# A change to a kernel

A Trainium2 kernel in raw Bass. Each change is traced through the code before it is run; then its result is given, and at the end why.

## The inputs

From the reference program:

~~~python
D_MODEL = 1024
BATCH = 1
SEQ = 128
DEPTH = 2
DEC_BATCH = 1
DEC_SEQ = 512
PAST_LEN = 128
GRID_W = 64
D_SSM = 1024
HEAD_DIM_SSM = 64
N_HEADS_SSM = D_SSM // HEAD_DIM_SSM
N_GROUPS_SSM = 4
D_STATE = 128
D_CONV = 5
SSD_CHUNK = 128
CONV_DIM = D_SSM + 2 * N_GROUPS_SSM * D_STATE
D_GMLP = 1024
N_GROUPS_GMLP = 8
GMLP_GROUP_DIM = D_GMLP // N_GROUPS_GMLP
GMLP_CHUNK = 128
IN_SIZES = (CONV_DIM, D_SSM, 2 * N_HEADS_SSM, D_GMLP, D_GMLP, D_GMLP, D_MODEL, D_MODEL)
D_IN = CONV_DIM + D_SSM + 2 * N_HEADS_SSM + 3 * D_GMLP + 2 * D_MODEL
EPS = 1e-6
kernel_name = 'hybrid_ssd_gmlp_diffusion_step'
_drawn_inputs = setup_inputs
def setup_inputs(seed: int = 0) -> dict:
    key = jax.random.key(seed)
    ks = jax.random.split(key, 24)
    nrm = jax.random.normal
    f32 = jnp.float32
    dt_lo = CONV_DIM + D_SSM
    dt_hi = dt_lo + 2 * N_HEADS_SSM
    w_in = nrm(ks[5], (DEPTH, D_MODEL, D_IN), f32) * D_MODEL ** -0.5
    w_in = w_in.at[:, :, dt_lo:dt_hi].multiply(0.1)
    dt_init = jnp.exp(jax.random.uniform(ks[8], (DEPTH, 2, N_HEADS_SSM), f32,
                                         np.log(1e-3), np.log(1e-1)))
    dt_bias = dt_init + jnp.log(-jnp.expm1(-dt_init))
    return {
        'x_prompt': nrm(ks[0], (BATCH, SEQ, D_MODEL), f32),
        'x_sample': nrm(ks[1], (DEC_BATCH, DEC_SEQ, D_MODEL), f32),
        'state_ssm': 0.5 * nrm(ks[2], (DEC_BATCH, DEPTH, 2, N_HEADS_SSM, HEAD_DIM_SSM, D_STATE), f32),
        'c': nrm(ks[3], (DEC_BATCH, D_MODEL), f32),
        'c_ctx': nrm(ks[4], (D_MODEL,), f32),
        'w_ada': nrm(ks[6], (DEPTH, D_MODEL, 3 * D_MODEL), f32) * 0.5 * D_MODEL ** -0.5,
        'b_ada': 0.01 * nrm(ks[7], (DEPTH, 3 * D_MODEL), f32),
        'norm_w': 1.0 + 0.1 * nrm(ks[9], (DEPTH, D_MODEL), f32),
        'w_in': w_in,
        'conv_w': nrm(ks[10], (DEPTH, D_CONV, CONV_DIM), f32) * D_CONV ** -0.5,
        'conv_b': 0.01 * nrm(ks[11], (DEPTH, CONV_DIM), f32),
        'dt_bias': dt_bias,
        'a_log': jnp.log(jax.random.uniform(ks[12], (DEPTH, 2, N_HEADS_SSM), f32, 1.0, 16.0)),
        'd_skip': 1.0 + 0.1 * nrm(ks[13], (DEPTH, N_HEADS_SSM), f32),
        'ssm_norm_w': 1.0 + 0.1 * nrm(ks[14], (DEPTH, D_SSM), f32),
        'w_out_m': nrm(ks[15], (DEPTH, D_SSM, D_MODEL), f32) * D_SSM ** -0.5,
        'sgu_ln_w': 1.0 + 0.1 * nrm(ks[16], (DEPTH, D_GMLP), f32),
        'sgu_ln_b': 0.1 * nrm(ks[17], (DEPTH, D_GMLP), f32),
        'w_sp': nrm(ks[18], (DEPTH, N_GROUPS_GMLP, GMLP_CHUNK, GMLP_CHUNK), f32) * GMLP_CHUNK ** -0.5,
        'b_sp': 1.0 + 0.1 * nrm(ks[19], (DEPTH, N_GROUPS_GMLP, GMLP_CHUNK), f32),
        'w_out_g': nrm(ks[20], (DEPTH, D_GMLP, D_MODEL), f32) * D_GMLP ** -0.5,
        'w_out': nrm(ks[21], (DEPTH, D_MODEL, D_MODEL), f32) * D_MODEL ** -0.5,
        'final_norm_w': 1.0 + 0.1 * nrm(ks[22], (D_MODEL,), f32),
    }
def setup_inputs(seed=0):
    import zlib
    import numpy as np
    out = dict(_drawn_inputs(seed))
    spreads = {}
    factors = {'conv_b': 2.886,
     'd_skip': 12.576,
     'sgu_ln_w': 5.518,
     'sgu_ln_b': 4.897,
     'b_sp': 5.325,
     'ssm_norm_w': 2.768}
    for name, (base, spread) in spreads.items():
        noise = np.random.default_rng([zlib.crc32(name.encode()), seed]).standard_normal(out[name].shape)
        drawn = base * np.exp(spread * noise) if base else spread * noise
        out[name] = __import__('jax').numpy.asarray(drawn.astype(out[name].dtype))
    for name, factor in factors.items():
        out[name] = (out[name] * factor).astype(out[name].dtype)
    return out
~~~

## The kernel

This version passes the check below. Parts that the changes do not touch are left out, as marked.

~~~python
from contextlib import ExitStack
import concourse.bass as bass
from concourse import mybir
P = 128
DEPTH, DM = 2, 1024
KC = DM // P
CTX, LAT = 128, 512
TOK = CTX + LAT
HALF = TOK // 2
GW, GH = 64, LAT // 64
NCH = TOK // P
NH, HD, NG = 16, 64, 4
HPG = NH // NG
GC = HPG * HD
TAPS = 5
PAD = TAPS // 2
CW = CTX + PAD + LAT
LAT0 = CTX + PAD
RAW = CW + 2 * PAD
PITCH = (RAW + 7) // 8 * 8
NCONV = 16
EPS = 1e-6
N_TILES = 1 + NCONV + 8 + 16 + 8 + 32 + 8
# ... lines 24 to 29 stand in the diff
    if p in V_AT:
        return 17 + V_AT.index(p)
    if p >= T_OUT or p < T_G:
# ... lines 33 to 45 left out
NU = len(A_UNITS)
# ... lines 47 to 59 left out
def tp_no(what, n):
    return TPS.index((what, n)) + 1
# ... lines 62 to 68 stand in the diff
JOB_AT = [{T_M + 2: 1, T_M + 6: 2, T_M + 10: 3, T_M + 14: 4, T_OUT + 1: 5, T_OUT + 5: 6}, {T_M + 6: 7, T_M + 10: 8}]
def ada_step(L, p):
# ... lines 71 to 89 left out
        self.eng, self.sem, self.n = eng, sem, 0
# ... lines 91 to 94 left out
    def wait(self, n=None):
        self.eng.wait_ge(self.sem, self.n if n is None else n)
    def link(self, ins):
        self.mark(ins)
        self.wait()
def build(nc, xT, wts, wada, cT, bada, normw, finalw, ssmw, convw, dtb, alog, dskip, lnw, lnb,
# ... lines 101 to 104 left out
    def region(nbytes):
        at = pos[0]
        pos[0] += (nbytes + 31) // 32 * 32
        assert pos[0] <= nc.sbuf_usable_end, pos[0]
        return at
    def place(name, shape, at, dt=F32):
        return nc.alloc_sbuf_tensor_at(name, shape, dt, offset=at)
    def new(name, shape, dt=F32):
        n = 4
        for s in shape[1:]:
            n *= s
# ... lines 116 to 122 stand in the diff
    r_v = region(ACTB)
    v_tok = place("v_tok", [P, KC, NCH, P], r_v)
# ... lines 125 to 131 stand in the diff
    r_r = region(ACTB)
    mh_hi = place("mh_hi", [P, KC, TOK], r_r, F32R)
    r_x = region(ACTB)
    x_tok = place("x_tok", [P, NCH, DM], r_x)
    xr = place("xr", [P, KC, TOK], r_x)
# ... lines 137 to 142 stand in the diff
    cv = place("cv", [P, 2, PITCH], r_t + 8 * PITCH)
    cvt = place("cvt", [P, PITCH], r_t + 16 * PITCH)
# ... lines 145 to 158 left out
    c_buf = [place(f"c_buf{i}", [P, TOK], r_c + i * TOK * 4) for i in range(5)]
    xw = place("xw", [P, 2, 2, HPG, HD], r_c + 2 * TOK * 4)
    bt = place("bt", [P, 2, P], r_c + 2 * TOK * 4 + 4096)
    dtx = place("dtx", [P, 4, NCH, 32], r_c + TOK * 4)
# ... lines 163 to 168 left out
    tm = place("tm", [P, NCH, 64], r_a1)
# ... lines 170 to 174 left out
    ssq = place("ssq", [P, TOK], r_cum)
# ... lines 176 to 178 left out
    ones = new("ones", [P, P])
    c_sb = new("c_sb", [P, KC, 2])
    sc = new("sc", [P, 2, KC, 2])
    mods = new("mods", [P, DEPTH * 3, 2, KC])
    amul = new("amul", [P, DEPTH, 2, KC])
    bada_sb = new("bada_sb", [P, DEPTH * 3, KC])
    normw_sb = new("normw_sb", [P, DEPTH, KC])
# ... lines 186 to 188 left out
    dtb_sb = new("dtb_sb", [32, DEPTH])
# ... lines 190 to 196 left out
    rv = new("rv", [P, NCH, 1])
    rst = new("rst", [P, 2, NCH])
    eps_sb = new("eps_sb", [P, 1])
# ... lines 200 to 205 stand in the diff
        return ctx.enter_context(nc.semaphore(name))
    w_landed = [sem("w_landed0"), sem("w_landed1")]
    w_split, tile_done, w_go = sem("w_split"), sem("tile_done"), sem("w_go")
    acc_free = [sem("acc_free0"), sem("acc_free1")]
    consts_in, consts_made, x_in = sem("consts_in"), sem("consts_made"), sem("x_in")
    x_stored, out_done, wsp_in = sem("x_stored"), sem("out_done"), sem("wsp_in")
    st_in, st_stored = sem("st_in"), sem("st_stored")
    ada_in = [sem("ada_in0"), sem("ada_in1")]
    ada_used, ada_mm = sem("ada_used"), sem("ada_mm")
    pre_in = [sem(f"pre_in{i}") for i in range(2 * NF)]
    row_mm, row_out, job_read = sem("row_mm"), sem("row_out"), sem("job_read")
    c_in, ct_ready, sc_ready = sem("c_in"), sem("ct_ready"), sem("sc_ready")
    sq_ready, sq_used, ssq_ready, stat_ready = sem("sq_ready"), sem("sq_used"), sem("ssq_ready"), sem("stat_ready")
    root_ready, rstd_ready, rbc_ready = sem("root_ready"), sem("rstd_ready"), sem("rbc_ready")
    hpre_ready, hhi_ready, h_ready = sem("hpre_ready"), sem("hhi_ready"), sem("h_ready")
    dte_arg, dte_ready = sem("dte_arg"), sem("dte_ready")
    dtu_ready, dtl_ready = sem("dtu_ready"), sem("dtl_ready")
    ea_ready, diag_ready, ea_mm = sem("ea_ready"), sem("diag_ready"), sem("ea_mm")
    tmT_ready, tm_ready, cum_mm = sem("tmT_ready"), sem("tm_ready"), sem("cum_mm")
    cum_stored, cum_in = sem("cum_stored"), [sem("cum_in0"), sem("cum_in1")]
    cumT_mm, cum_ready, ex_arg, ex_ready = sem("cumT_mm"), sem("cum_ready"), sem("ex_arg"), sem("ex_ready")
    pads_ready, cv_ready, cvt_ready, conv_done = sem("pads_ready"), sem("cv_ready"), sem("cvt_ready"), sem("conv_done")
    tp_ready, tp_out, ln_ready = sem("tp_ready"), sem("tp_out"), sem("ln_ready")
    bt_mm, bt_ready, xw_ready, s_mm, s_out = sem("bt_mm"), sem("bt_ready"), sem("xw_ready"), sem("s_mm"), sem("s_out")
    scan_done, vvar, vroot = sem("scan_done"), sem("vvar"), sem("vroot")
    fbg_ready, t_ready, d_ready, e_ready = sem("fbg_ready"), sem("t_ready"), sem("d_ready"), sem("e_ready")
    gm_ready, gb_ready = sem("gm_ready"), sem("gb_ready")
    m_ready, y_out, y_ready = sem("m_ready"), sem("y_out"), sem("y_ready")
    zt_ready = sem("zt_ready")
    pbb_mm, pbb_ready, sp_mm, sp_used = sem("pbb_mm"), sem("pbb_ready"), sem("sp_mm"), sem("sp_used")
# ... lines 236 to 241 stand in the diff
    def ada_first(n):
        return ada_pre[:, n, :, :] if n < 4 * NF - 1 else ada_st[:, 0, :, :]
    def acc_of(t):
        return acc[t % 2]
    def f(ap):
        return ap.bitcast(F32)
    def chunk_off(c):
# ... lines 249 to 254 stand in the diff
        return buf[:, 0:TOK].rearrange("p (b n) -> p b n", b=2)
    block = ctx.enter_context(nc.Block())
    @block.sync
    def _(sp):
        def weight(t, slot):
            src = wts[t // N_TILES * N_TILES + weight_at(t % N_TILES), :, :]
            sp.dma_start(w_st[:, slot, :], src).then_inc(w_landed[slot], 16)
        def ada(n):
            if n >= 2:
                sp.wait_ge(ada_used, 4 + n - 1)
            L, q, hf = JOBS_LATER[n // 4]
            sp.dma_start(ada_st[:, n % 2, :, :], wada[L, q, hf, n % 4, :, :, :]).then_inc(ada_in[n % 2], 16)
# ... lines 267 to 305 left out
    def _(pool):
        own = Chain(pool, s_pool)
# ... lines 308 to 312 left out
        for d in range(2):
            nc.gpsimd.affine_select(out=tri[:, d, :], in_=tri[:, d, :], compare_op=ALU.is_ge, fill=0.0,
                                    base=-d, pattern=[[1, P]], channel_multiplier=-1)
        nc.gpsimd.affine_select(out=maskb[:, :], in_=maskb[:, :], compare_op=ALU.is_ge, fill=0.0,
                                base=0, pattern=[[-1, P]], channel_multiplier=1)
        nc.gpsimd.affine_select(out=ident[:, :], in_=ident[:, :], compare_op=ALU.not_equal, fill=1.0,
                                base=0, pattern=[[-1, P]], channel_multiplier=1).then_inc(consts_made, 1)
        def split(slot, landed, done):
            pool.wait_ge(w_landed[slot], landed)
            if done is not None:
                pool.wait_ge(tile_done, done)
                pool.sem_inc(w_go, 1)
            nc.gpsimd.tensor_copy(w_hi[:, slot, :], w_st[:, slot, :]).then_inc(s_pool, 1)
        def split_lo(slot, n):
            pool.wait_ge(s_pool, n)
# ... lines 328 to 336 stand in the diff
                split_lo(slot, 2 * i + (base + slot + 1))
# ... lines 338 to 344 stand in the diff
            a, s = acc_of(t), t % 2
            for k in range(KC):
                cols = slice(k * P, (k + 1) * P)
                for n, (w, x) in enumerate(((w_hi, hi), (w_lo, hi), (w_hi, lo))):
# ... lines 349 to 355 stand in the diff
                for at, hook in hooks:
                    if at == k + 1:
                        hook()
        def job_mm(n):
            pe.wait_ge(ada_used, 4 * (n + 1))
            pe.wait_ge(job_read, DVE_FIRST if n == 0 else NF + n - 1)
# ... lines 362 to 377 left out
        def first_tp(n):
            pe.wait_ge(row_out, n + 1)
            if n > 0:
                pe.wait_ge(job_read, n if n < DVE_FIRST else n + 1)
# ... lines 382 to 385 left out
        def stat_mm(n):
            pe.wait_ge(ssq_ready, n + 1)
# ... lines 388 to 393 stand in the diff
                last = mm(xcols((X[0], X[1]), c), rst[:, 1, c:c + 1].broadcast_to([P, P]), ident[:, :],
                          start=True, stop=True)
            last.then_inc(rbc_ready, 1)
        def transposes(src, n):
            if n > 1:
                pe.wait_ge(tp_out, n - 1)
            for c in range(NCH):
# ... lines 401 to 407 stand in the diff
            last.then_inc(tmT_ready, 1)
            if L == 0:
                pe.wait_ge(diag_ready, 1)
                mm(X[3][:, 0:32 * DEPTH], ones[0:32, :], ea_diag[:, :, :].rearrange("p l h -> p (l h)"),
                   start=True, stop=True).then_inc(ea_mm, 1)
# ... lines 413 to 505 left out
        stat_bc(0)
        first_mm(2)
        job_mm(0)
# ... lines 509 to 517 stand in the diff
                transposes(lambda c: xo[:, j % 2, chunk_off(c):chunk_off(c) + P], 16 * L + tp_no("x", j))
            def v_transposes(j):
                evacuated(pe, T0 + V_AT[j])
                transposes(lambda c: c_buf[j % 2][:, P * c:P * (c + 1)], 16 * L + tp_no("v", j))
            def stand(what, n):
                return lambda: {"a": lambda: a_burst(L, n), "x": lambda: x_transposes(n),
                                "v": lambda: v_transposes(n), "pbb": lambda: pbb_products(L),
# ... lines 525 to 534 stand in the diff
                tile(T0 + p, *h, hooks=within(p))
                tile(T0 + p + 1, yg_hi, yg_lo, ready=(yghi_ready, yg_ready, L) if j == 0 else None,
                     hooks=within(p + 1))
# ... lines 538 to 540 left out
            for j in range(8):
                p = T_M + 2 * j
                tile(T0 + p, *h)
                if j == 0:
                    stat_mm(2 * L + 1)
                if p in JOB_AT[L]:
                    job_mm(JOB_AT[L][p])
# ... lines 548 to 557 stand in the diff
        own = Chain(act, s_act)
        A = nc.scalar.activation
        def free(t, ins):
            ins.then_inc(acc_free[t % 2], 1)
        def pieces(a, dst_ctx, dst_lat, L, parts=P):
            n0 = (HALF - CTX) // GW
            if L % 2 == 0:
                lat = dst_lat.rearrange("p (r w) -> p r w", w=GW)
            else:
                lat = dst_lat.rearrange("p (w r) -> p r w", r=GH)
            return [(dst_ctx, a[0:parts, 0, 0:CTX]),
# ... lines 569 to 583 stand in the diff
            A(dst[:, 1:NCH, :], X[0][:, :].rearrange("p (c n) -> p c n", n=P), ACT.Copy)
            A(dst[:, 0, :], X[1][:, 0:P], ACT.Copy).then_inc(tp_out, 1)
        act.wait_ge(c_in, 16)
        A(sc[:, 0, :, :], c_sb[:, :, :], ACT.Tanh, scale=0.5).then_inc(ct_ready, 1)
        def row_copy(n):
# ... lines 589 to 591 left out
            A(ada_row[:, n % 2, :], acc[n % 2][0:2, 0, :], ACT.Copy).then_inc(row_out, 1)
        row_copy(0)
        act.wait_ge(x_in, 16)
        for k in range(KC):
# ... lines 596 to 622 stand in the diff
                    n = NU * L + a
                    act.wait_ge(s_mm, n)
                    cols = slice(g * GC, (g + 1) * GC)
                    if c == 0:
                        if g > 0 or L > 0:
                            act.wait_ge(st_stored, 32 * (NG * L + g))
                        A(ctx_st[:, :], X[3][:, :], ACT.Copy).then_inc(s_out, 1)
# ... lines 630 to 651 left out
            def conv_tanh(i):
                n = NCONV * L + i
                act.wait_ge(cv_ready, n + 1)
                if n > 0:
                    act.wait_ge(conv_done, n)
                A(cvt[:, 0:CW], cv[:, i % 2, 0:CW], ACT.Tanh).then_inc(cvt_ready, 1)
            def copies(p):
                for k, what, n in stands(p):
                    if what == "x":
                        x_copy(n)
                    elif what == "v":
                        v_copy(n)
                    elif what == "a":
# ... lines 665 to 671 stand in the diff
                        act.wait_ge(tmT_ready, L + 1)
                    elif j == 1:
                        act.wait_ge(tm_ready, L + 1)
# ... lines 675 to 693 stand in the diff
                            .then_inc(cum_stored, 16)
                    act.wait_ge(ex_arg, L + 1)
                    A(ex[:, :, :, :], ex[:, :, :, :], ACT.Exp).then_inc(ex_ready, 1)
                if i == 9:
                    act.dma_start(lnb_sb[:, :], lnb[L:L + 1, :].rearrange("l (k p) -> p (l k)", p=P),
# ... lines 699 to 707 stand in the diff
            def load_cum(b):
# ... lines 709 to 780 left out
            for j in range(8):
# ... lines 782 to 787 left out
                if j == 0:
                    root(2 * L + 1)
                    act.wait_ge(rbc_ready, 2 * L + 2)
                    A(c_buf[2][:, CTX:TOK], X[0][:, :], ACT.Copy, scale=0.5)
                    A(c_buf[2][:, 0:CTX], X[1][:, 0:P], ACT.Copy, scale=0.5).then_inc(ry_ready, 1)
                else:
                    merge_hi(j - 1)
            merge_hi(KC - 1)
# ... lines 796 to 802 stand in the diff
    @block.vector
    def _(dve):
        own = Chain(dve, s_dve)
        TT, STT, TS = nc.vector.tensor_tensor, nc.vector.scalar_tensor_tensor, nc.vector.tensor_scalar
        def free(t, ins):
            ins.then_inc(acc_free[t % 2], 1)
        def per_head(ap, w):
            return ap.unsqueeze(2).broadcast_to([P, ap.shape[1], w])
        def ada(n):
            job, part = n // 4, n % 4
            if job == 0:
                src = ada_first(4 * DVE_FIRST + n)
                dve.wait_ge(pre_in[(4 * DVE_FIRST + n) // 2], 32)
            else:
                src = ada_st[:, n % 2, :, :]
                dve.wait_ge(ada_in[n % 2], 16 * ((n - 4) // 2 + 1))
            if part == 0 and job >= 2:
                dve.wait_ge(ada_mm, DVE_FIRST + 1 if job == 2 else NF + job - 2)
            if part > 0:
                dve.wait_ge(ada_used, n)
            for kk in range(2):
                k = 2 * part + kk
                for v in range(2):
                    o, w, s = ada_acc[job % 2][:, v, :], src[:, kk, :], sc[:, 1, k, v:v + 1]
                    ins = TS(o, w, s, None, ALU.mult) if k == 0 else \
                        STT(out=o, in0=w, scalar=s, in1=o, op0=ALU.mult, op1=ALU.add)
                    if kk == 1 and v == 1:
                        ins.then_inc(ada_used, 1)
                    else:
                        own.mark(ins)
                if kk == 0:
                    own.wait()
        def job_out(n):
            L, q, hf = (JOBS_FIRST + JOBS_LATER)[n]
            dve.wait_ge(ada_mm, n + 1)
            cols = slice(4 * hf, 4 * hf + 4)
            total = X[2][:, 0:8].rearrange("p (v j) -> p v j", v=2)
            if n == DVE_FIRST or n >= NF:
                total = job_sum[:, :, :]
                for v in range(2):
                    last = nc.vector.tensor_reduce(total[:, v, :], X[2 + v][:, :].rearrange("p (j n) -> p j n", n=P),
                                                   AXX, ALU.add)
                own.link(last)
            TT(mods[:, 3 * L + q, :, cols], total,
# ... lines 847 to 862 stand in the diff
            dve.wait_ge(root_ready, n + 1)
            nc.vector.reciprocal(rst[:, 1, :], rst[:, 0, :]).then_inc(rstd_ready, 1)
        dve.wait_ge(ct_ready, 1)
        own.link(STT(out=sc[:, 1, :, :], in0=sc[:, 0, :, :], scalar=1.0, in1=c_sb[:, :, :], op0=ALU.add, op1=ALU.mult))
        TS(sc[:, 1, :, :], sc[:, 1, :, :], 0.5, None, ALU.mult).then_inc(sc_ready, 1)
        dve.wait_ge(consts_in, 16 * 9)
        dve.wait_ge(consts_made, 1)
# ... lines 870 to 926 stand in the diff
            def decay_args():
# ... lines 928 to 960 left out
            if L == 0:
                dve.wait_ge(ea_ready, 1)
                for d in range(DEPTH):
                    last = TS(ea_diag[:, d, :], ident[0:32, 0:32], ea[:, d:d + 1], None, ALU.mult)
# ... lines 965 to 974 stand in the diff
                for tap in (0, 1, 3, 4):
                    ins = STT(out=o, in0=r[:, tap:tap + CW], scalar=w[:, tap:tap + 1], in1=o,
                              op0=ALU.mult, op1=ALU.add)
                    if tap < 4:
# ... lines 979 to 984 stand in the diff
                else:
                    dst = xo[:, i % 2, 0:CW]
                    if i >= 10:
# ... lines 988 to 997 stand in the diff
            def scan(n):
# ... lines 999 to 1002 left out
                if n >= 2:
                    own.wait()
# ... lines 1005 to 1160 left out
            def merge_lo(k):
                dve.wait_ge(mhi_ready, 8 * L + k + 1)
                TT(mh_lo[:, k, :], mg[:, k, :], f(mh_hi[:, k, :]), ALU.subtract).then_inc(mh_ready, 1)
            rstd(2 * L + 1)
            for j in range(8):
# ... lines 1166 to 1172 left out
                dve.wait_ge(tile_done, t + 2)
# ... lines 1174 to 1178 left out
                STT(out=mg[:, j, :], in0=mga[:, j, :], scalar=0.5, in1=mg[:, j, :],
                    op0=ALU.mult, op1=ALU.add).then_inc(mg_ready, 1)
                if p in JOB_AT[L]:
# ... lines 1182 to 1189 stand in the diff
                dve.wait_ge(tile_done, t + 1)
                n0 = HALF
                for v, cols, src in ((0, slice(0, CTX), acc_of(t)[:, 0, 0:CTX]),
                                     (1, slice(CTX, n0), acc_of(t)[:, 0, CTX:HALF]),
                                     (1, slice(n0, TOK), acc_of(t)[:, 1, 0:HALF])):
# ... lines 1195 to 1206 stand in the diff
            for cols, r in ((slice(0, CTX), X[1][:, 0:CTX]), (slice(CTX, TOK), X[0][:, 0:LAT])):
                last = STT(out=xr[:, k, cols], in0=xr[:, k, cols], scalar=finalw_sb[:, k:k + 1], in1=r,
# ... lines 1209 to 1211 left out
def kernel(**inputs):
# ... lines 1213 to 1218 left out
        L, _, n = w.shape
# ... lines 1220 to 1254 left out
    st = nc.dram_tensor("st", (DEPTH, 2, P, DM), F32, kind="ExternalOutput").ap()
# ... lines 1256 to 1260 left out
    new = np.asarray(r.results[0]["st"]).transpose(0, 1, 3, 2).reshape(1, DEPTH, 2, NH, HD, P)
    return (np.ascontiguousarray(y[None, :CTX]), np.ascontiguousarray(y[None, CTX:]), np.ascontiguousarray(new))
~~~

## The check

Each version is built for the chip and then run in the instruction-level simulator with its race detector on. The run must end, and the outputs must be finite and agree with the reference within bounds. A version can fail by a data race, a semaphore race, a deadlock, NaN or inf, wrong values, a read of memory that it has not written, or a refusal by the build. The simulator fills memory that was never written with NaN and refuses most reads of bytes that still belong to an earlier tile.

## Change 1, to the kernel above

~~~diff
--- before.py
+++ after.py
@@ -24,6 +24,7 @@
 CONV_AT = tuple(p for p in range(1, 25) if p % 3)
 V_AT = tuple(range(3, 25, 3))
 T_UZ, T_G, T_ZM, T_M, T_OUT = 25, 41, 57, 65, 81
+RAWT = 3
 def weight_at(p):
     if p in CONV_AT:
         return 1 + CONV_AT.index(p)
@@ -62,7 +63,7 @@
 JOBS_FIRST = [(0, q, h) for q in (1, 0) for h in (0, 1)]
 NF = len(JOBS_FIRST)
 DVE_FIRST = 2
-JOBS_LATER = [(0, 2, 0), (0, 2, 1)] + [(1, q, h) for q in range(3) for h in (0, 1)]
+JOBS_LATER = [(0, 2, 0), (0, 2, 1)] + [(1, q, h) for q in (1, 0, 2) for h in (0, 1)]
 ADA_AT = [[T_ZM + 2 * n + 2 for n in range(4)] + [T_M + n + 1 for n in range(16)] + [T_OUT + n + 1 for n in range(4)],
           [T_M + n + 1 for n in range(8)]]
 ADA_BASE = (0, 24)
@@ -116,7 +117,9 @@
         return place(name, shape, region(n), dt)
     ACTB = KC * TOK * 4
     h_hi = new("h_hi", [P, KC, TOK], F32R)
-    h_lo = new("h_lo", [P, KC, TOK], F32R)
+    r_hl = region(ACTB)
+    h_lo = place("h_lo", [P, KC, TOK], r_hl, F32R)
+    h_pre = place("h_pre", [P, KC, TOK], r_hl)
     w_st = new("w_st", [P, 2, KC * P])
     w_hi = new("w_hi", [P, 2, KC * P], F32R)
     w_lo = new("w_lo", [P, 2, KC * P], F32R)
@@ -125,7 +128,8 @@
     yg_hi = place("yg_hi", [P, KC, TOK], r_v, F32R)
     mg = place("mg", [P, KC, TOK], r_v)
     mh_lo = place("mh_lo", [P, KC, TOK], r_v, F32R)
-    r_uz = region(ACTB)
+    r_uz = region(KC * (TOK + 2) * 4)
+    p_lo = place("p_lo", [P, KC, TOK + 2], r_uz, F32R)
     uz = place("uz", [P, KC, TOK], r_uz)
     yg_lo = place("yg_lo", [P, KC, TOK], r_uz, F32R)
     mga = place("mga", [P, KC, TOK], r_uz)
@@ -137,6 +141,7 @@
     r_bc = region(8 * CW * 4)
     bc = place("bc", [P, 8, CW], r_bc)
     ym_lo = place("ym_lo", [P, KC, TOK], r_bc, F32R)
+    p_hi = place("p_hi", [P, KC, TOK + 2], r_bc, F32R)
     r_t = region(ACTB)
     ym_hi = place("ym_hi", [P, KC, TOK], r_t, F32R)
     raw = place("raw", [P, 2, PITCH], r_t)
@@ -200,6 +205,7 @@
     warm = new("warm", [P, 1])
     job_sum = new("job_sum", [P, 2, 4])
     lnb_sb = new("lnb_sb", [P, KC])
+    bsh = new("bsh", [P, RAWT, 2])
     acc = [ctx.enter_context(nc.psum_tensor(f"acc{i}", [P, 2, 512], F32)) for i in range(2)]
     X = [ctx.enter_context(nc.psum_tensor(f"X{i}", [P, 512], F32)) for i in range(4)]
     def sem(name):
@@ -236,6 +242,11 @@
     ya_ready, yghi_ready, yg_ready = sem("ya_ready"), sem("yghi_ready"), sem("yg_ready")
     yT_mm, y2_ready, ymhi_ready, ym_ready = sem("yT_mm"), sem("y2_ready"), sem("ymhi_ready"), sem("ym_ready")
     ry_ready, gt_ready, mg_ready, mhi_ready, mh_ready = sem("ry_ready"), sem("gt_ready"), sem("mg_ready"), sem("mhi_ready"), sem("mh_ready")
+    pool_pre = sem("pool_pre")
+    pre0_ready, amul_ready, rs_ready = sem("pre0_ready"), sem("amul_ready"), sem("rs_ready")
+    phi_ready, plo_ready, sh_ready = sem("phi_ready"), sem("plo_ready"), sem("sh_ready")
+    part_ready, part_out, sum_ready = sem("part_ready"), sem("part_out"), sem("sum_ready")
+    dtrow_ready, raw_ready = sem("dtrow_ready"), sem("raw_ready")
     fin_ready, mga_in = sem("fin_ready"), sem("mga_in")
     mga_out = [sem("mga_out0"), sem("mga_out1")]
     s_act, s_dve, s_pool = sem("s_act"), sem("s_dve"), sem("s_pool")
@@ -249,6 +260,8 @@
         return 0 if c == 0 else LAT0 + P * (c - 1)
     def xcols(pair, c):
         return pair[1][:, 0:P] if c == 0 else pair[0][:, P * (c - 1):P * c]
+    def sq_base(n):
+        return 7 * n - max(n - 1, 0) // 2
     def evacuated(eng, t):
         eng.wait_ge(acc_free[t % 2], t // 2 + 1)
     def halves(buf):
@@ -328,9 +341,17 @@
             nc.gpsimd.tensor_tensor(w_lo[:, slot, :], w_st[:, slot, :], f(w_hi[:, slot, :]),
                                     ALU.subtract).then_inc(w_split, 1)
         base = own.n
-        for slot in range(2):
-            split(slot, 16, None)
-            split_lo(slot, base + slot + 1)
+        split(0, 16, None)
+        split_lo(0, base + 1)
+        pool.wait_ge(rs_ready, 1)
+        pool.wait_ge(amul_ready, 1)
+        for k in range(KC):
+            for v, cols in ((0, slice(0, CTX)), (1, slice(CTX, TOK))):
+                nc.gpsimd.tensor_scalar(h_pre[:, k, cols], xr[:, k, cols], amul[:, 0, v, k:k + 1], None, ALU.mult)                    .then_inc(pool_pre, 1)
+            pool.wait_ge(pool_pre, 2 * k + 2)
+            nc.gpsimd.tensor_tensor(h_pre[:, k, :], h_pre[:, k, :], c_buf[4][:, :], ALU.mult).then_inc(pre0_ready, 1)
+        split(1, 16, None)
+        split_lo(1, base + 2)
         with pool.Fori(1, DEPTH * N_TILES // 2) as i:
             for slot in range(2):
                 split(slot, 16 * i + 16, 2 * i + slot - 1)
@@ -338,7 +359,7 @@
     @block.tensor
     def _(pe):
         mm = nc.tensor.matmul
-        def tile(t, hi, lo, ready=None, hooks=()):
+        def tile(t, hi, lo, ready=None, hooks=(), more=0):
             pe.wait_ge(w_split, t + 1)
             if t >= 2:
                 pe.wait_ge(acc_free[t % 2], t // 2)
@@ -349,7 +370,8 @@
                     if ready is not None and n != 1:
                         pe.wait_ge(ready[n // 2], 8 * ready[2] + k + 1)
                     for hf in range(2):
-                        last = mm(a[:, hf, 0:HALF], w[:, s, cols], x[:, k, hf * HALF:(hf + 1) * HALF],
+                        n1 = HALF + hf * more
+                        last = mm(a[:, hf, 0:n1], w[:, s, cols], x[:, k, hf * HALF:hf * HALF + n1],
                                   start=(k == 0 and n == 0), stop=(k == KC - 1 and n == 2))
                 if k == KC - 1:
                     last.then_inc(tile_done, 1)
@@ -388,6 +410,17 @@
             for c in range(NCH):
                 last = mm(X[0][:, c:c + 1], ssq[:, P * c:P * (c + 1)], ones[:, 0:1], start=True, stop=True)
             last.then_inc(stat_ready, 1)
+        def stat_part(n):
+            pe.wait_ge(ssq_ready, n + 1)
+            for c in range(NCH):
+                last = mm(X[0][:, c:c + 1], ssq[:, P * c:P * (c + 1)], ones[:, 0:1], start=True, stop=True)
+            last.then_inc(part_ready, 1)
+        def stat_last(n):
+            pe.wait_ge(part_out, n // 2)
+            pe.wait_ge(sq_ready, 8 * n + KC)
+            for c in range(NCH):
+                last = mm(X[0][:, 8 + c:9 + c], c_buf[3][:, P * c:P * (c + 1)], ones[:, 0:1], start=True, stop=True)
+            last.then_inc(stat_ready, 1)
         def stat_bc(n):
             pe.wait_ge(rstd_ready, n + 1)
             for c in range(NCH):
@@ -401,7 +434,7 @@
                 last = nc.tensor.transpose(xcols((X[0], X[1]), c), src(c), ident[:, :])
             last.then_inc(tp_ready, 1)
         def dt_transposes(L):
-            evacuated(pe, L * N_TILES)
+            pe.wait_ge(dtrow_ready, L + 1)
             for c in range(NCH):
                 last = nc.tensor.transpose(X[2][:, 32 * c:32 * (c + 1)], c_buf[0][0:32, P * c:P * (c + 1)],
                                            ident[0:32, 0:32])
@@ -509,9 +542,6 @@
         first_tp(2)
         for L in range(DEPTH):
             T0 = L * N_TILES
-            if L > 0:
-                stat_mm(2 * L)
-                stat_bc(2 * L)
             h = (h_hi, h_lo)
             def x_transposes(j):
                 pe.wait_ge(conv_done, NCONV * L + 9 + j)
@@ -525,10 +555,23 @@
                                 "sp": lambda: spatial(L, n), "b": lambda: b_burst(L, n)}[what]()
             def within(p):
                 return [(k, stand(what, n)) for k, what, n in stands(p)]
-            tile(T0, *h, ready=(hhi_ready, h_ready, L))
+            if L == 0:
+                tile(T0, *h, ready=(hhi_ready, h_ready, L))
+            else:
+                pe.wait_ge(sh_ready, 2 * L)
+                tile(T0, p_hi, p_lo, ready=(phi_ready, plo_ready, L - 1), more=2,
+                     hooks=[(4, lambda: stat_last(2 * L)), (6, lambda: stat_bc(2 * L))])
             for p in range(1, T_G):
-                tile(T0 + p, *h, hooks=within(p) if p > 1 else [(4, lambda: dt_transposes(L))])
-                if p == 2:
+                hooks = within(p)
+                if p == 1:
+                    hooks = [((4, 6)[L], lambda: dt_transposes(L))]
+                if L > 0 and p < RAWT:
+                    tile(T0 + p, p_hi, p_lo, hooks=hooks, more=2)
+                elif L > 0 and p == RAWT:
+                    tile(T0 + p, *h, ready=(hhi_ready, h_ready, L), hooks=hooks)
+                else:
+                    tile(T0 + p, *h, hooks=hooks)
+                if p == (2, 6)[L]:
                     dt_cums2(L)
             for j in range(8):
                 p = T_G + 2 * j
@@ -548,10 +591,11 @@
                 tile(T0 + p + 1, ym_hi, ym_lo, ready=(ymhi_ready, ym_ready, L) if j == 0 else None,
                      hooks=[(5, lambda: stat_bc(2 * L + 1))] if j == 0 else [])
             for j in range(8):
-                tile(T0 + T_OUT + j, mh_hi, mh_lo, ready=(mhi_ready, mh_ready, L) if j == 0 else None)
+                tile(T0 + T_OUT + j, mh_hi, mh_lo, ready=(mhi_ready, mh_ready, L) if j == 0 else None,
+                     hooks=[(6, lambda: stat_part(2 * L + 2))] if j == 7 else [])
                 if T_OUT + j in JOB_AT[L]:
                     job_mm(JOB_AT[L][T_OUT + j])
-        stat_mm(2 * DEPTH)
+        stat_last(2 * DEPTH)
         stat_bc(2 * DEPTH)
     @block.scalar
     def _(act):
@@ -569,15 +613,26 @@
                     (lat[:, 0:n0, :], a[0:parts, 0, CTX:HALF].rearrange("p (r w) -> p r w", w=GW)),
                     (lat[:, n0:GH, :], a[0:parts, 1, 0:HALF].rearrange("p (r w) -> p r w", w=GW))]
         def root(n):
-            act.wait_ge(stat_ready, n + 1)
-            A(rst[:, 0, :], X[0][:, 0:NCH], ACT.Sqrt, scale=1.0 / DM, bias=eps_sb[:, 0:1]).then_inc(root_ready, 1)
+            if n % 2 == 1 or n == 0:
+                act.wait_ge(stat_ready, n + 1)
+                A(rst[:, 0, :], X[0][:, 0:NCH], ACT.Sqrt, scale=1.0 / DM, bias=eps_sb[:, 0:1]).then_inc(root_ready, 1)
+            else:
+                act.wait_ge(sum_ready, n // 2)
+                A(rst[:, 0, :], rst[:, 0, :], ACT.Sqrt, scale=1.0 / DM, bias=eps_sb[:, 0:1]).then_inc(root_ready, 1)
+        def part_copy(n):
+            act.wait_ge(part_ready, n // 2)
+            A(rst[:, 0, :], X[0][:, 0:NCH], ACT.Copy).then_inc(part_out, 1)
+        def rs_copy(n):
+            act.wait_ge(rbc_ready, n + 1)
+            A(c_buf[4][:, CTX:TOK], X[0][:, :], ACT.Copy)
+            A(c_buf[4][:, 0:CTX], X[1][:, 0:P], ACT.Copy).then_inc(rs_ready, 1)
         def warm_root():
             own.link(A(warm[:, :], eps_sb[:, :], ACT.Sqrt))
         def square(n, k, src):
             if k >= 2:
-                act.wait_ge(sq_used, 7 * n + k - 1)
+                act.wait_ge(sq_used, sq_base(n) + k - 1)
             elif n > 0:
-                act.wait_ge(ssq_ready, n)
+                act.wait_ge(stat_ready, n)
             A(c_buf[2 + k % 2][:, :], src, ACT.Square).then_inc(sq_ready, 1)
         def tp_copy(dst, n):
             act.wait_ge(tp_ready, n)
@@ -596,27 +651,58 @@
             square(0, k, xr[:, k, :])
         row_copy(1)
         root(0)
+        rs_copy(0)
         row_copy(2)
         act.wait_ge(consts_in, 16 * 9)
         A(ea[:, :], ea[:, :], ACT.Exp).then_inc(ea_ready, 1)
         act.wait_ge(job_read, NF)
         for L in range(DEPTH):
             T0 = L * N_TILES
-            if L > 0:
+            def h_high(k):
+                if L == 0:
+                    act.wait_ge(pre0_ready, k + 1)
+                else:
+                    act.wait_ge(hpre_ready, k + 1)
+                for v, cols in ((0, slice(0, CTX)), (1, slice(CTX, TOK))):
+                    last = A(h_hi[:, k, cols], h_pre[:, k, cols], ACT.Identity, bias=mods[:, 3 * L, v, k:k + 1])
+                last.then_inc(hhi_ready, 1)
+            def dt_exp():
+                act.wait_ge(dte_arg, L + 1)
+                A(dtx[:, 0, :, :], dtx[:, 0, :, :], ACT.Exp, scale=-1.0).then_inc(dte_ready, 1)
+            def dt_log():
+                act.wait_ge(dtu_ready, L + 1)
+                A(dtx[:, 2, :, :], dtx[:, 1, :, :], ACT.Ln).then_inc(dtl_ready, 1)
+            def raw_row(i):
+                r = raw[:, i % 2, :]
+                return r[:, PAD:PAD + CTX], r[:, PAD + LAT0:PAD + LAT0 + LAT]
+            dt_row = c_buf[0][0:32, 0:CTX], c_buf[0][0:32, CTX:TOK]
+            if L == 0:
+                for k in range(KC):
+                    h_high(k)
+                act.wait_ge(tile_done, T0 + 1)
+                for dst, src in pieces(acc_of(T0), *dt_row, L, 32):
+                    last = A(dst, src, ACT.Identity, bias=dtb_sb[:, L:L + 1])
+                free(T0, last)
+                act.wait_ge(acc_free[T0 % 2], T0 // 2 + 1)
+                act.sem_inc(dtrow_ready, 1)
+                dt_exp()
+                dt_log()
+            else:
                 root(2 * L)
-            for k in range(KC):
-                act.wait_ge(hpre_ready, 8 * L + k + 1)
-                for v, cols in ((0, slice(0, CTX)), (1, slice(CTX, TOK))):
-                    last = A(h_hi[:, k, cols], c_buf[k % 4][:, cols], ACT.Identity, bias=mods[:, 3 * L, v, k:k + 1])
-                last.then_inc(hhi_ready, 1)
-            act.wait_ge(tile_done, T0 + 1)
-            for dst, src in pieces(acc_of(T0), c_buf[0][0:32, 0:CTX], c_buf[0][0:32, CTX:TOK], L, 32):
-                last = A(dst, src, ACT.Identity, bias=dtb_sb[:, L:L + 1])
-            free(T0, last)
-            act.wait_ge(dte_arg, L + 1)
-            A(dtx[:, 0, :, :], dtx[:, 0, :, :], ACT.Exp, scale=-1.0).then_inc(dte_ready, 1)
-            act.wait_ge(dtu_ready, L + 1)
-            A(dtx[:, 2, :, :], dtx[:, 1, :, :], ACT.Ln).then_inc(dtl_ready, 1)
+                rs_copy(2 * L)
+                h_high(0)
+                evacuated(act, T0)
+                for n, (dst, src) in enumerate(pieces(halves(c_buf[2]), *dt_row, L, 32)):
+                    last = A(dst, src, ACT.Identity, bias=bsh[0:32, 0, min(n, 1):min(n, 1) + 1])
+                last.then_inc(dtrow_ready, 1)
+                for k in range(1, KC):
+                    h_high(k)
+                act.wait_ge(pads_ready, L + 1)
+                for i in range(RAWT - 1):
+                    evacuated(act, T0 + 1 + i)
+                    for n, (dst, src) in enumerate(pieces(halves(c_buf[(3, 2)[i]]), *raw_row(i), L)):
+                        last = A(dst, src, ACT.Identity, bias=bsh[:, 1 + i, min(n, 1):min(n, 1) + 1])
+                    last.then_inc(raw_ready, 1)
             def a_copies(a):
                 if a > 0:
                     c, g = A_UNITS[a - 1]
@@ -665,7 +751,8 @@
                         a_copies(n)
             for p in range(1, T_UZ):
                 t = T0 + p
-                act.wait_ge(tile_done, t + 1)
+                if p in V_AT or L == 0 or p >= RAWT:
+                    act.wait_ge(tile_done, t + 1)
                 if p in V_AT:
                     j = V_AT.index(p)
                     if j == 0:
@@ -675,19 +762,25 @@
                     else:
                         act.wait_ge(tp_ready, 16 * L + tp_no("v", j - 2))
                     free(t, A(halves(c_buf[j % 2]), acc_of(t)[:, :, 0:HALF], ACT.Gelu_apprx_tanh))
+                    if L > 0 and j == 0:
+                        copies(p + 1)
+                        conv_tanh(0)
+                        dt_exp()
+                        continue
                     conv_tanh(2 * j + 1)
                     copies(p + 1)
                     continue
                 i = CONV_AT.index(p)
+                if L > 0 and i < RAWT - 1:
+                    continue
                 if i >= 2:
                     act.wait_ge(cv_ready, NCONV * L + i - 1)
                 else:
                     act.wait_ge(pads_ready, L + 1)
-                r = raw[:, i % 2, :]
-                for dst, src in pieces(acc_of(t), r[:, PAD:PAD + CTX], r[:, PAD + LAT0:PAD + LAT0 + LAT], L):
+                for dst, src in pieces(acc_of(t), *raw_row(i), L):
                     last = A(dst, src, ACT.Copy)
                 free(t, last)
-                if i == 4:
+                if i == (4, 5)[L]:
                     act.wait_ge(cum_ready, L + 1)
                     for d in range(2):
                         act.dma_start(cum_dram[L, NH * d:NH * (d + 1), :], cum_t[32 * d:32 * d + NH, :])\
@@ -699,9 +792,16 @@
                                   allow_slow_non_contiguous=True).then_inc(wsp_in, 16)
                     act.dma_start(states[0][:, :], h0[L, 0, :, :]).then_inc(st_in, 16)
                     act.dma_start(states[2 * (NCH - 2) + 1][:, :], h0[L, 1, :, :]).then_inc(st_in, 16)
+                if L > 0 and i == 2:
+                    conv_tanh(1)
+                    dt_log()
+                    copies(p + 1)
+                    continue
                 copies(p + 1)
                 if i % 2 == 0:
                     conv_tanh(i)
+                elif L > 0 and i == 3:
+                    conv_tanh(2)
             act.dma_start(wsp_sb[:, :, :], wsp[L, :, :, :]).then_inc(wsp_in, 16)
             act.dma_start(pbb[:, :, :].rearrange("p g n -> p (g n)"), bsp[L:L + 1, :].partition_broadcast(P))\
                 .then_inc(wsp_in, 16)
@@ -796,7 +896,18 @@
             warm_root()
             for j in range(8):
                 evacuated(act, T0 + T_OUT + j)
+                if j == 7:
+                    part_copy(2 * L + 2)
                 square(2 * L + 2, j, xr[:, j, :])
+                if L < DEPTH - 1:
+                    act.wait_ge(amul_ready, L + 2)
+                    for v, cols in ((0, slice(0, CTX)), (1, slice(CTX, TOK))):
+                        last = A(p_hi[:, j, cols], xr[:, j, cols], ACT.Copy, scale=amul[:, L + 1, v, j:j + 1])
+                    last.then_inc(phi_ready, 1)
+                    if j == 6:
+                        act.wait_ge(job_read, 10)
+                        A(p_hi[:, :, TOK:TOK + 2], mods[:, 3 * (L + 1), :, :].rearrange("p v k -> p k v"), ACT.Copy)\
+                            .then_inc(sh_ready, 1)
             if L < DEPTH - 1:
                 act.dma_start(x_mid, xr[:, :, :]).then_inc(x_stored, 16)
         root(2 * DEPTH)
@@ -847,16 +958,17 @@
                bada_sb[:, 3 * L + q, cols].unsqueeze(1).broadcast_to([P, 2, 4]), ALU.add).then_inc(job_read, 1)
             dve.wait_ge(job_read, n + 1)
             if q == 1 and hf == 1:
-                own.link(STT(out=amul[:, L, :, :], in0=mods[:, 3 * L + 1, :, :], scalar=1.0,
-                             in1=normw_sb[:, L, :].unsqueeze(1).broadcast_to([P, 2, KC]),
-                             op0=ALU.add, op1=ALU.mult))
+                STT(out=amul[:, L, :, :], in0=mods[:, 3 * L + 1, :, :], scalar=1.0,
+                    in1=normw_sb[:, L, :].unsqueeze(1).broadcast_to([P, 2, KC]),
+                    op0=ALU.add, op1=ALU.mult).then_inc(amul_ready, 1)
+                dve.wait_ge(amul_ready, L + 1)
         def add_square(n, k):
             dve.wait_ge(sq_ready, 8 * n + k + 1)
             src = c_buf[2 + k % 2][:, :]
             ins = nc.vector.tensor_copy(ssq[:, :], src) if k == 0 else TT(ssq[:, :], ssq[:, :], src, ALU.add)
-            if k < KC - 1:
+            if k < KC - (1 if n % 2 or n == 0 else 2):
                 ins.then_inc(sq_used, 1)
-                dve.wait_ge(sq_used, 7 * n + k + 1)
+                dve.wait_ge(sq_used, sq_base(n) + k + 1)
             else:
                 ins.then_inc(ssq_ready, 1)
         def rstd(n):
@@ -870,57 +982,80 @@
         job_out(0)
         for k in range(KC):
             add_square(0, k)
+        rstd(0)
+        ada(0)
+        job_out(1)
+        for n in range(1, 4):
+            ada(n)
         own.link(TS(convw_sb[:, :, :, :], convw_sb[:, :, :, :], 0.5, None, ALU.mult))
-        ada(0)
-        rstd(0)
-        ada(1)
-        job_out(1)
-        ada(2)
-        ada(3)
         for L in range(DEPTH):
             T0 = L * N_TILES
-            if L > 0:
-                rstd(2 * L)
-            lag = 1 if L > 0 else 3
-            dve.wait_ge(rbc_ready, 2 * L + 1)
-            SEG = ((0, slice(0, CTX), X[1][:, 0:CTX]), (1, slice(CTX, TOK), X[0][:, 0:LAT]))
-            for k in range(KC + lag):
-                if k < KC:
-                    if k >= 4:
-                        dve.wait_ge(h_ready, 8 * L + k - 3)
-                    for v, cols, r in SEG:
-                        last = STT(out=c_buf[k % 4][:, cols], in0=xr[:, k, cols], scalar=amul[:, L, v, k:k + 1],
-                                   in1=r, op0=ALU.mult, op1=ALU.mult)
-                    last.then_inc(hpre_ready, 1)
-                if L == 0 and k == lag - 1:
-                    job_out(2)
-                    job_out(3)
-                if k >= lag:
-                    kk = k - lag
-                    dve.wait_ge(hhi_ready, 8 * L + kk + 1)
-                    for v, cols, r in SEG:
-                        last = STT(out=h_lo[:, kk, cols], in0=c_buf[kk % 4][:, cols],
-                                   scalar=mods[:, 3 * L, v, kk:kk + 1], in1=f(h_hi[:, kk, cols]),
-                                   op0=ALU.add, op1=ALU.subtract)
-                    last.then_inc(h_ready, 1)
-            dve.wait_ge(h_ready, 8 * (L + 1))
             for at in (0, PAD + CTX, RAW - PAD):
                 last = nc.vector.memset(raw[:, :, at:at + PAD], 0.0)
             last.then_inc(pads_ready, 1)
-            def dt_softplus():
-                e, u, lu, x = (dtx[:, i, :, :] for i in range(4))
+            SEG = ((0, slice(0, CTX), X[1][:, 0:CTX]), (1, slice(CTX, TOK), X[0][:, 0:LAT]))
+            def h_low(k):
+                dve.wait_ge(hhi_ready, 8 * L + k + 1)
+                for v, cols, r in SEG:
+                    last = STT(out=h_lo[:, k, cols], in0=h_pre[:, k, cols], scalar=mods[:, 3 * L, v, k:k + 1],
+                               in1=f(h_hi[:, k, cols]), op0=ALU.add, op1=ALU.subtract)
+                last.then_inc(h_ready, 1)
+            def before(k):
+                for v, cols, r in SEG:
+                    last = STT(out=h_pre[:, k, cols], in0=xr[:, k, cols], scalar=amul[:, L, v, k:k + 1],
+                               in1=r, op0=ALU.mult, op1=ALU.mult)
+                last.then_inc(hpre_ready, 1)
+            def unscaled(i):
+                t = T0 + i
+                rows = 32 if i == 0 else P
+                dve.wait_ge(tile_done, t + 1)
+                cols = acc_of(t)[0:rows, 1, HALF:HALF + 2]
+                if i == 0:
+                    TS(bsh[0:32, 0, :], cols, dtb_sb[:, L:L + 1], None, ALU.add)
+                else:
+                    nc.vector.tensor_copy(bsh[:, i, :], cols)
+                if i == 2:
+                    dve.wait_ge(dtrow_ready, L + 1)
+                free(t, TT(halves(c_buf[(2, 3, 2)[i]])[0:rows], acc_of(t)[0:rows, :, 0:HALF],
+                           halves(c_buf[4])[0:rows], ALU.mult))
+            if L == 0:
+                job_out(2)
+                job_out(3)
+                for k in range(KC):
+                    h_low(k)
+            else:
+                dve.wait_ge(stat_ready, 2 * L + 1)
+                dve.wait_ge(part_out, L)
+                TT(rst[:, 0, :], rst[:, 0, :], X[0][:, 8:8 + NCH], ALU.add).then_inc(sum_ready, 1)
+                rstd(2 * L)
+                dve.wait_ge(rbc_ready, 2 * L + 1)
+                before(0)
+                dve.wait_ge(rs_ready, L + 1)
+                unscaled(0)
+                for k in range(1, KC):
+                    before(k)
+                unscaled(1)
+                for k in range(5):
+                    h_low(k)
+                unscaled(2)
+                for k in range(5, KC):
+                    h_low(k)
+            e, u, lu, dtv = (dtx[:, i, :, :] for i in range(4))
+            def dt_abs():
                 dve.wait_ge(tmT_ready, L + 1)
-                own.link(nc.vector.tensor_copy(x, X[2][:, 0:32 * NCH].rearrange("p (c h) -> p c h", h=32)))
-                STT(out=e, in0=x, scalar=-1.0, in1=x, op0=ALU.mult, op1=ALU.max).then_inc(dte_arg, 1)
+                own.link(nc.vector.tensor_copy(dtv, X[2][:, 0:32 * NCH].rearrange("p (c h) -> p c h", h=32)))
+                STT(out=e, in0=dtv, scalar=-1.0, in1=dtv, op0=ALU.mult, op1=ALU.max).then_inc(dte_arg, 1)
+            def dt_plus():
                 dve.wait_ge(dte_ready, L + 1)
                 TS(u, e, 1.0, None, ALU.add).then_inc(dtu_ready, 1)
                 dve.wait_ge(dtu_ready, L + 1)
                 STT(out=e, in0=u, scalar=1.0, in1=e, op0=ALU.subtract, op1=ALU.subtract)
+            def dt_finish():
                 dve.wait_ge(dtl_ready, L + 1)
                 own.link(nc.vector.reciprocal(u, u))
                 own.link(TT(e, e, u, ALU.mult))
                 own.link(TT(lu, lu, e, ALU.subtract))
-                own.link(STT(out=tm[:, :, 0:32], in0=x, scalar=0.0, in1=lu, op0=ALU.max, op1=ALU.add))
+                own.link(STT(out=tm[:, :, 0:32], in0=dtv, scalar=0.0, in1=lu, op0=ALU.max, op1=ALU.add))
                 STT(out=tm[:, :, 32:64], in0=tm[:, :, 0:32], scalar=-1.0,
                     in1=ea_bc[:, L, :].unsqueeze(1).broadcast_to([P, NCH, 32]), op0=ALU.mult, op1=ALU.mult)\
                     .then_inc(tm_ready, 1)
@@ -965,10 +1100,16 @@
                 last.then_inc(diag_ready, 1)
                 dve.wait_ge(ea_mm, 1)
                 own.link(nc.vector.tensor_copy(ea_bc[:, :, :], X[3][:, 0:32 * DEPTH].rearrange("p (l h) -> p l h", h=32)))
-            dt_softplus()
+            if L == 0:
+                dt_abs()
+                dt_plus()
+                dt_finish()
             for i in range(NCONV):
                 ch = (i + 8) % NCONV
-                evacuated(dve, T0 + CONV_AT[i])
+                if L > 0 and i < RAWT - 1:
+                    dve.wait_ge(raw_ready, (RAWT - 1) * (L - 1) + i + 1)
+                else:
+                    evacuated(dve, T0 + CONV_AT[i])
                 w = convw_sb[:, L, ch, :]
                 r, o = raw[:, i % 2, :], cv[:, i % 2, 0:CW]
                 own.link(TS(o, r[:, PAD:PAD + CW], w[:, PAD:PAD + 1], w[:, TAPS:TAPS + 1], ALU.mult, ALU.add))
@@ -979,6 +1120,8 @@
                         own.link(ins)
                     else:
                         ins.then_inc(cv_ready, 1)
+                if L > 0 and i == 1:
+                    dt_plus()
                 dve.wait_ge(cvt_ready, NCONV * L + i + 1)
                 if i < 8:
                     dst = bc[:, i, :]
@@ -988,10 +1131,14 @@
                         dve.wait_ge(tp_ready, 16 * L + tp_no("x", i - 10))
                 STT(out=dst, in0=cvt[:, 0:CW], scalar=1.0, in1=cv[:, i % 2, 0:CW],
                     op0=ALU.add, op1=ALU.mult).then_inc(conv_done, 1)
-                if i == 2:
+                if L > 0 and i == 0:
+                    dt_abs()
+                if L > 0 and i == 1:
+                    dt_finish()
+                if i == (2, 3)[L]:
                     decay_args()
                     cum_rows()
-                if i == 5:
+                if i == (5, 6)[L]:
                     state_weights()
                 for a in {10: (0, 1), 11: (2,), 12: (3,), 13: (4, 5), 14: (6,), 15: (7, 8)}.get(i, ()):
                     a_unit(a)
@@ -1182,8 +1329,9 @@
                     job_out(NF - 1 + JOB_AT[L][p])
                 if j > 0:
                     merge_lo(j - 1)
+                if j == 7:
+                    merge_lo(KC - 1)
                 later(p + 1)
-            merge_lo(KC - 1)
             dve.wait_ge(x_in, 16 * (L + 2))
             for j in range(8):
                 t = T0 + T_OUT + j
@@ -1195,12 +1343,24 @@
                     last = STT(out=xr[:, j, cols], in0=src, scalar=mods[:, 3 * L + 2, v, j:j + 1],
                                in1=xr[:, j, cols], op0=ALU.mult, op1=ALU.add)
                 free(t, last)
-                if j > 0:
-                    add_square(2 * L + 2, j - 1)
                 if T_OUT + j - 1 in JOB_AT[L]:
                     job_out(NF - 1 + JOB_AT[L][T_OUT + j - 1])
+                if j < 7:
+                    add_square(2 * L + 2, j)
+                if L < DEPTH - 1:
+                    dve.wait_ge(phi_ready, 8 * L + j + 1)
+                    for v, cols in ((0, slice(0, CTX)), (1, slice(CTX, TOK))):
+                        last = STT(out=p_lo[:, j, cols], in0=xr[:, j, cols], scalar=amul[:, L + 1, v, j:j + 1],
+                                   in1=f(p_hi[:, j, cols]), op0=ALU.mult, op1=ALU.subtract)
+                    last.then_inc(plo_ready, 1)
+                    if j == 6:
+                        dve.wait_ge(sh_ready, 2 * L + 1)
+                        TT(p_lo[:, :, TOK:TOK + 2], mods[:, 3 * (L + 1), :, :].rearrange("p v k -> p k v"),
+                           f(p_hi[:, :, TOK:TOK + 2]), ALU.subtract).then_inc(sh_ready, 1)
                 later(T_OUT + j)
-            add_square(2 * L + 2, 7)
+        dve.wait_ge(stat_ready, 2 * DEPTH + 1)
+        dve.wait_ge(part_out, DEPTH)
+        TT(rst[:, 0, :], rst[:, 0, :], X[0][:, 8:8 + NCH], ALU.add).then_inc(sum_ready, 1)
         rstd(2 * DEPTH)
         dve.wait_ge(rbc_ready, 2 * DEPTH + 1)
         for k in range(KC):
~~~

### Trace

**Step 1. Hunks, in order.**
- `RAWT = 3`; `JOBS_LATER` runs layer 1 in order q = 1, 0, 2.
- `h_pre` shares `r_hl` with `h_lo`. `p_lo` goes on `r_uz`, enlarged by 64 B, and `p_hi` on `r_bc`. `bsh` is new. Growth is under 100 B.
- New semaphores; `sq_base`.
- Pool builds layer 0's `h_pre` between the two first splits.
- PE: `tile(more=2)`, `stat_part`, `stat_last`, and layer 1 tiles 0 to 2 on `p_hi`/`p_lo`. `dt_transposes` waits on `dtrow_ready`, and `dt_cums2` moves to p = 6 in layer 1.
- ACT: `root`, `part_copy`, `rs_copy`, `h_high`, the dt pieces, a shifted tanh order, and `p_hi` writes in T_OUT.
- DVE: `amul_ready`, shorter square sums, `before`/`h_low`/`unscaled`, split softplus, `p_lo`, moved `merge_lo`.

**Step 2. Overlays.** `CW` = 128+2+512 = 642 = `TOK + 2`, so `p_hi` fills `r_bc` exactly.
- Its old tenant `ym_lo` is read by T_M tiles. ACT writes `p_hi[0]` after `evacuated(act, T0 + T_OUT)`, and PE matmuls complete in order.
- `p_lo` replaces `mga`, whose reader is the earlier DVE STT into `mg`.
- Layer 1's `bc` write at conv 0 needs `cvt_ready`. That tanh follows `tile_done` of p = 3, after tiles 0 to 2 have read `p_hi`.
- `h_lo[k]` overwrites `h_pre[k]` element for element, after `hhi_ready` shows ACT has read it.

**Step 3. Start of layer 0.** Could Pool and the others wait in a ring? Pool needs `rs_ready` 1 and `amul_ready` 1.
- ACT `rs_copy(0)` follows `root(0)` and `rbc_ready` 1, with DVE `rstd(0)` right after the squares.
- `amul_ready` comes from `job_out(1)` (q = 1, hf = 1), after `ada(0)`.
- `split(0)` is already done, so tile 0's weight is ready; `split(1)` follows the eight products.
- `pool_pre` reaches 2, 4, ..., 16 against `2 * k + 2`. Loop waits on `s_pool` start at base + 3 after two splits, as `2 * i + (base + slot + 1)` asks.
- Pool's `xr` read is ordered by ACT's `x_in` wait ahead of `rs_ready`.
- `h_high` runs after `job_read` 4. DVE reaches `job_out(3)` before any `h_low`, and `row_copy(2)` precedes ACT's wait. No ring forms.

**Step 4. Square counts.** `sq_base` gives 0, 7, 14, 20, 27 for n = 0..4. Increments per n are 7, 7, 6, 7, and Python parses the condition as `(n % 2 or n == 0)`.
- For n = 2, square 7 waits 14 + 6 = 20, supplied by `add_square` k = 5, the previous reader of `c_buf[3]`. k = 6 raises `ssq_ready` to 3.
- `stat_ready` counts 1..5 over `stat_mm(0)`, n = 1, `stat_last(2)`, n = 3, `stat_last(4)`. DVE waits 3 in layer 1 and 5 at the end.

**Step 5. End of layer 0.** `job_out(NF - 1 + JOB_AT)` gives jobs 4..9. Job 7 is (1,1,1), setting `amul_ready` 2 at T_M + 14, before ACT's wait in T_OUT. Job 9 is (1,0,1), run by DVE at j = 6.
- Does ACT's `job_read` 10 at j = 6 block? DVE frees the tile, runs `job_out(9)`, then waits on square 6. ACT issues that square before its `job_read` wait.
- `job_mm(6)` wants `ada_used` 28 = 4 + 24. The last ada step is at T_OUT + 4, before it. `sh_ready` goes 1 (ACT), 2 (DVE); PE waits for 2.
- `stat_part` in tile T_OUT + 7 waits for `ssq_ready` 3, which needs tile T_OUT + 6 only. `part_copy` then reads columns 0:5, and `stat_last` writes 8:13 after `part_out` 1. The skill's PSUM page says `first_mm` clears bits, not data, and nothing accumulates here.

**Step 6. Layer 1, tiles 0 to 2.** T0 = 89, an odd accumulator. Half 1 has 322 columns from `x[:, k, 320:642]`; the shift product lands in `acc[:, 1, 320:322]`, which `unscaled` reads. 322 fits a 512-column bank.
- Tile 89 waits `acc_free[1]` ≥ 44, and odd tiles 1..87 give 44. DVE frees 89, 90 and 91; ACT's `continue` skips its frees of 90 and 91.
- Tile 0: hook 4 runs `stat_last`, hook 6 `stat_bc`. DVE adds, ACT roots on `sum_ready` 1, DVE inverts. Neither depends on tile 0 finishing.
- Tile 1, hook 6, waits `dtrow_ready` 2, from ACT after `unscaled(0)`. That needs tile 0 and `rs_ready` 2, and ACT's `h_high(0)` needs only `before(0)`.
- `c_buf[3]` is rewritten by `unscaled(1)` after `stat_ready`; `c_buf[2]` by `unscaled(2)` after `dtrow_ready` 2.
- `bsh` is written before the freeing TT on the same DVE queue.
- Scaling precedes ACT's token rearrangement in `pieces`, so token order agrees. rstd·(amul·x)W + shift·W is the old product.

**Step 7. Layer 1 conv order.**
- ACT runs p3: tanh 0, dt_exp; p4: tanh 1, dt_log; p5: tanh 2; p6: tanh 3; p7: tanh 4; p9: tanh 5.
- DVE conv 0 ends, then `dt_abs` supplies dt_exp. In conv 1, `dt_plus` comes after `cv_ready` and supplies dt_log, and `dt_finish` closes.
- `tm_ready` is met before the p = 6 Gelu overwrites `c_buf[1]`.
- `decay_args` at conv 3 meets `dt_cums2` after tile 6, and ACT's `cum_ready` wait moves to i = 5, after it. `state_weights` at i = 6 follows ACT's exp.
- `raw_ready` waits are 1 and 2, as incremented. The bodies of `decay_args` and `dt_cums2` are left out.

**Step 8. X[0] and X[1] in layer 1.** After `rbc_ready` 3, DVE `before(0)` reads `X[1]`, then `X[0]`. ACT `rs_copy(2)` waits on the same value and reads `X[0]`, then `X[1]`. Nothing orders them until `rs_ready`, waited on after `before(0)`. The PSUM page says two engines on one bank and quadrant collide on silicon, reads included. So this overlap is a hazard for the chip. As data it is two reads, with no write between: the next PE write to `X[0]` follows `h_ready` and the p = 3 evacuation. It is a fault here only if the race check counts read against read, which no printed line settles.

**Step 9. Operands.** ACT Copy with `scale=amul[...]` takes a per-partition pointer scale, which the ScalarE page allows. Pool touches only SBUF. `merge_lo(KC - 1)` at j = 7 waits on `merge_hi(KC - 1)`, which does not depend on later DVE work.

**Step 10. Weighing.** Counts, overlays and values agree in every printed place. The riskiest new reuse, `p_hi` under `bc`, is closed by `act.wait_ge(tile_done, t + 1)` at p = 3 ahead of `conv_tanh(0)`. The open doubt is the concurrent reads of `X[0]`/`X[1]`, a possible bank conflict (B). A pass is the likelier forecast.

Verdict before the run: it passes the check (chance of passing: 66 in 100).

### Result

The version failed with a data race.

~~~text
PsumBankConflict: PSUM bank conflict (core 0): Activation READ(X0) and the earlier DVE READ(X0) both use PSUM bank 4, partitions 0-31, and nothing orders them: the earlier instruction is DVE instruction #808 and engine Activation is only synchronized with DVE instructions through #806.
Prior Instruction I-14612 : DVE TensorScalarPtr out=[dt.float32@h_pre_51_set+128:[[5120, 128], [1, 512]]] in=[dt.float32@xr_65_set+128:[[5120, 128], [1, 512]], dt.float32@amul_119_set+24:[[32, 128], [1, 1]], dt.float32@X0_set:[[512, 128], [1, 512]]] op0=AluOpType.mult reverse0=False op1=AluOpType.mult reverse1=False apply_transpose=False is_tensor_scalar_addr=False is_scalar_tensor_tensor=True is_tensor_tensor_scan=False negate_second_output=False  update:S[hpre_ready]++1
Current Instruction I-12070 : ACT Activation wait:S[rbc_ready]>=3 out=[dt.float32@c_buf4_89_set+128:[[640, 128], [1, 512]]] in=[dt.float32@X0_set:[[512, 128], [1, 512]], 0, 1, 0] func=ActivationFunctionType.Copy 
~~~

## Trying a fix

Step 8 found it: DVE #808 is `before(0)` reading X0, bank 4; the Activation read gated by `rbc_ready` 3 is the first copy in `rs_copy(2)`. Moving DVE's existing `rs_ready` 2 wait ahead of `before(0)` orders both X0 and X1 reads.

~~~diff
--- before.py
+++ after.py
@@ -1030,6 +1030,6 @@
                 rstd(2 * L)
                 dve.wait_ge(rbc_ready, 2 * L + 1)
+                dve.wait_ge(rs_ready, L + 1)
                 before(0)
-                dve.wait_ge(rs_ready, L + 1)
                 unscaled(0)
                 for k in range(1, KC):
~~~

`rs_ready` 2 comes from the second copy of `rs_copy(2)`, so ACT has finished with both banks before DVE reads either. ACT needs only `root(2)` and `rbc_ready` 3 to get there, so no ring forms, and no count or space changes. Later `before(k)` calls stay behind the same wait. The remaining risk is a second fault in layer 1's reordered convolution or softplus, which the first stop may have hidden. Chance of passing: 69 in 100.

The patched version passed the check.

The run confirms that the ordered reads pass the check and that no second fault followed; the patched version was not run on a chip. The patch cures the fault: DVE now reads both banks after ACT's copies. It gives up only the chance for DVE and ACT to read different ones of the two banks at the same time. In place of the patch, a wait on `hpre_ready` 1 in ACT before `rs_copy(2 * L)` would also order the pair; added to the patch, it would close a ring. No run tested it.

## Why change 1 failed

The rule comes from the PSUM page of the Trainium skill: two engines on one bank and quadrant at the same time collide, a ScalarE read with a VectorE read included. A chip would raise `PSUM_COLLISION` and could return wrong data if the reads overlap (not run). Before the change there was no `rs_copy`: ACT's `h_hi` copies read `c_buf`, and DVE alone read that broadcast.

The trace in hindsight. Step 8 found the exact pair and then discounted it: "As data it is two reads, with no write between", and "which no printed line settles". It assumed that a check for data races might ignore read against read. The printed check does not say whether it counts them, but the PSUM page that the step itself cites includes reads against reads among the collisions. With an unordered pair whose overlap the page calls an error, the step should have leaned to a failure.

Step 10 followed it: it named these reads as the open doubt and still called a pass the likelier forecast, which the run disproves. Its argument that the reuse of `r_bc` by `p_hi` is closed holds; the patched version passed with that reuse unchanged.

To carry over. When a change adds a second engine's access, read or write, to a PSUM bank and quadrant that another engine already uses, look for waits that order the two accesses. A shared wait on the producer does not order them, and two reads that overlap there collide as well.
